# A change to a kernel

A Trainium2 kernel in Tile. Each change is traced through the code before it is run; then its result is given, and at the end why.

## The inputs

From the reference program:

~~~python
D_MODEL = 1024
BATCH = 1
SEQ = 512
DEPTH = 2
MIX_WIDTH = D_MODEL
S5_WIDTH = MIX_WIDTH // 2
S5_GROUP_DIM = 16
S5_GROUPS = S5_WIDTH // S5_GROUP_DIM
S5_STATE = 64
S5_DT_MIN = 1e-3
S5_DT_MAX = 1e-1
HG_WIDTH = MIX_WIDTH - S5_WIDTH
HG_HEADS = 4
HG_HEAD_DIM = HG_WIDTH // HG_HEADS
GLA_HEADS = 4
GLA_KEY_WIDTH = D_MODEL // 2
GLA_VALUE_WIDTH = D_MODEL
GLA_DK = GLA_KEY_WIDTH // GLA_HEADS
GLA_DV = GLA_VALUE_WIDTH // GLA_HEADS
GLA_GATE_RANK = 16
GLA_GATE_NORM = 16.0
CHUNK = 64
FFN_HIDDEN = -(-8 * D_MODEL // (3 * 256)) * 256
N_EVEN = (DEPTH + 1) // 2
N_ODD = DEPTH // 2
EVEN_IN = S5_WIDTH + 4 * HG_WIDTH
ODD_IN = 2 * GLA_KEY_WIDTH + 2 * GLA_VALUE_WIDTH
N_MOD = 6
EPS = 1e-6
kernel_name = "hybrid_s5_hgrn2_gla_adaln_block"
~~~

The reference program's inputs, by name, type and shape:

~~~text
x: float32 [1, 512, 1024]
c: float32 [1, 1024]
ada_w: float32 [2, 1024, 6144]
ada_b: float32 [2, 6144]
norm_mix_g: float32 [2, 1024]
norm_ffn_g: float32 [2, 1024]
ev_w_in: float32 [1, 1024, 2560]
ev_w_out: float32 [1, 1024, 1024]
s5_lam_re: float32 [1, 32, 64]
s5_lam_im: float32 [1, 32, 64]
s5_b_re: float32 [1, 32, 64, 16]
s5_b_im: float32 [1, 32, 64, 16]
s5_c_re: float32 [1, 32, 16, 64]
s5_c_im: float32 [1, 32, 16, 64]
s5_d: float32 [1, 512]
s5_log_step: float32 [1, 32]
s5_w_glu: float32 [1, 512, 512]
s5_b_glu: float32 [1, 512]
hg_lb_logits: float32 [3, 512]
hg_norm_g: float32 [1, 128]
od_w_in: float32 [1, 1024, 3072]
od_w_a1: float32 [1, 1024, 16]
od_w_a2: float32 [1, 16, 512]
od_b_a: float32 [1, 512]
gla_norm_g: float32 [1, 256]
od_w_out: float32 [1, 1024, 1024]
ffn_w1: float32 [2, 1024, 2816]
ffn_w3: float32 [2, 1024, 2816]
ffn_w2: float32 [2, 2816, 1024]
final_norm_g: float32 [1024]
~~~

## The kernel

This version passes the check below. Parts that the changes do not touch are left out, as marked.

~~~python
import math
from contextlib import ExitStack, nullcontext
import concourse.bass as bass
import concourse.tile as tile
from concourse import mybir
from concourse._compat import with_exitstack
F32 = mybir.dt.float32
F32R = mybir.dt.float32r
U32 = mybir.dt.uint32
U8 = mybir.dt.uint8
I32 = mybir.dt.int32
AF = mybir.ActivationFunctionType
ALU = mybir.AluOpType
AX = mybir.AxisListType
P = 128
D = 1024
T = 512
KT = D // P
NB = T // P
HID = 2816
S5W = 512
EPS = 1e-6
SLOTS = {"n": 4, "X": 4, "sc": 2, "r": 8, "s": 16, "t": 13}
TABLES = {
# ... lines 25 to 28 left out
TH = (slice(0, T // 2), slice(T // 2, T))
LEVELS = (1, 2, 4, 8, 16, 32, 64)
MAGIC = 12582912.0
TWO_PI = 6.2831850051879883
# ... lines 33 to 44 left out
):
# ... lines 46 to 48 left out
    cp = ctx.enter_context(tc.tile_pool(name="cp", bufs=1))
    wp = ctx.enter_context(tc.tile_pool(name="wp", bufs=3))
    xp = ctx.enter_context(tc.tile_pool(name="xp", bufs=1))
    hp = ctx.enter_context(tc.tile_pool(name="hp", bufs=2))
    tp = ctx.enter_context(tc.tile_pool(name="tp", bufs=1))
    ap = ctx.enter_context(tc.tile_pool(name="ap", bufs=2))
    sp = ctx.enter_context(tc.tile_pool(name="sp", bufs=4))
    pm = ctx.enter_context(tc.tile_pool(name="pm", bufs=4, space=bass.MemoryType.PSUM))
    pa = ctx.enter_context(tc.tile_pool(name="pa", bufs=2, space=bass.MemoryType.PSUM))
    def tt(name, tag, shape=(P, T), dtype=F32):
        return tp.tile(list(shape), dtype, tag=tag, name=name, bufs=SLOTS[tag])
    def sm(name, shape, dtype=F32, bufs=4):
        return sp.tile(list(shape), dtype, name=name, tag=name, bufs=bufs)
    def const(name, shape, dtype=F32):
        return cp.tile(list(shape), dtype, name=name, tag=name)
    def mm_ps(name, shape=(P, T)):
        return pm.tile(list(shape), F32, tag="mm", name=name)
    def ps_a(name, shape=(P, T)):
        return pa.tile(list(shape), F32, tag="a", name=name)
    def ps_b(name, shape=(P, T)):
        return pa.tile(list(shape), F32, tag="b", name=name)
    V, A, G, PE = nc.vector, nc.scalar, nc.gpsimd, nc.tensor
    def act(o, i, f, **kw):
        return A.activation(out=o, in_=i, func=f, **kw)
    table = {"set": None, "last": None}
    order = mybir.DependencyInfo(mybir.DependencyClass.NoSync, mybir.DependencyReason.DATA)
    def tact(o, i, f, **kw):
        def queue(new):
            if table["last"] is not None:
                tc.add_manual_dep(new.ins, table["last"].ins.name, order, reason="table sets in order")
            table["last"] = new
        if table["set"] != TABLES[f]:
            table["set"] = TABLES[f]
            queue(A.preload_act_table_set(TABLES[f]))
        ins = act(o, i, f, **kw)
        queue(ins)
        return ins
    def ttv(e, o, a, b, op):
        e.tensor_tensor(out=o, in0=a, in1=b, op=op)
    def tsv(e, o, a, s1, op0, s2=None, op1=None):
        if s2 is None:
            e.tensor_scalar(out=o, in0=a, scalar1=s1, scalar2=None, op0=op0)
        else:
            e.tensor_scalar(out=o, in0=a, scalar1=s1, scalar2=s2, op0=op0, op1=op1)
    def stt(o, a, s, b, op0, op1):
        V.scalar_tensor_tensor(out=o, in0=a, scalar=s, in1=b, op0=op0, op1=op1)
# ... lines 95 to 100 left out
    xin = hp.tile([P, NB, D], F32, tag="h", name="xin", bufs=2)
# ... lines 102 to 140 left out
    V.tensor_copy(out=cols2, in_=tps[:, 0:32])
# ... lines 142 to 144 left out
    V.tensor_copy(out=cols1, in_=tps[:, 0:P])
    def ada_loads():
        for l, pieces in later:
            n = 2 * len(pieces)
            r = P // n
            src = ada_w[l].rearrange("(k z r) n -> k r z n", z=2, r=r)
            for k in range(4 * n):
                wr = wp.tile([P, 2, T], F32, tag="ar", name=f"ar{l}{pieces[0]}{k}", bufs=2)
                for g in range(n):
                    c0 = pieces[g // 2] * D + g % 2 * T
                    nc.sync.dma_start(out=wr[g * r : g * r + r], in_=src[k, :, :, c0 : c0 + T])
                for j in range(2):
                    yield wr[:, j, :]
    def ada_run():
        loads = ada_loads()
        nxt = [next(loads) for _ in range(2)]
        for l, pieces in later:
            n = 2 * len(pieces)
            acc = ap.tile([P, T], F32, tag="acc", name=f"acc{l}{pieces[0]}", bufs=1)
# ... lines 164 to 189 left out
    def ada_steps():
        n, upto = pace
        for _ in range(n):
            if len(done) < 2 + upto:
                next(ada, None)
    def ada_need(*ps):
        while not done.issuperset(ps):
            next(ada)
    pace = [0, 0]
    xT = [xp.tile([P, T], F32, name=f"x{m}", tag=f"x{m}") for m in range(KT)]
    def wraw(src, nk, name, cols=P):
        raw = wp.tile([P, nk, cols], F32, tag="raw", name=f"raw_{name}", bufs=3)
        nc.sync.dma_start(out=raw, in_=src.rearrange("(k p) n -> p k n", p=P))
        return raw
    def wsplit(raw, nk, name, cols=P, e=nc.vector):
        hi = wp.tile([P, nk, cols], F32R, tag="whi", name=f"whi_{name}", bufs=3)
        act(hi, raw, AF.Copy)
        lo = wp.tile([P, nk, cols], F32R, tag="wlo", name=f"wlo_{name}", bufs=3)
        ttv(e, lo, raw, hi.bitcast(F32), ALU.subtract)
        return hi, lo
    def wload(src, nk, name, cols=P):
        w = wsplit(wraw(src, nk, name, cols), nk, name, cols)
        ada_steps()
        return w
    def split(e, src, name, th, tl):
        hi = tt(f"hi_{name}", th, dtype=F32R)
        lo = tt(f"lo_{name}", tl, dtype=F32R)
        act(hi, src, AF.Copy)
        ttv(e, lo, src, hi.bitcast(F32), ALU.subtract)
        return hi, lo
    def blocks(w, cols=slice(0, P)):
        return [tuple(z[:, k, cols] for z in w) for k in range(w[0].shape[1])]
    def proj(ps, ws, acts, ts=slice(0, T), ks=None):
        n = len(ws)
        for i, ((hi, lo), (ah, al)) in enumerate(zip(ws, acts, strict=True)):
            if ks and i not in ks:
                continue
            PE.matmul(ps, lhsT=hi, rhs=ah[:, ts], start=(i == 0), stop=False)
            PE.matmul(ps, lhsT=hi, rhs=al[:, ts], start=False, stop=False)
            ins = PE.matmul(ps, lhsT=lo, rhs=ah[:, ts], start=False, stop=(i == n - 1))
        return ins
    def proj_halves(todo, acts):
        for ts in TH:
            for ps, ws in todo:
                proj(ps[:, ts], ws, acts, ts)
    def proj_tok(src, acts, name):
        half = KT // 2
        ws = [wload(src[i * half * P : (i + 1) * half * P, :], half, f"{name}{i}", 2 * P) for i in range(2)]
        res = []
        for b0 in range(0, NB, 2):
            ps = mm_ps(f"{name}{b0}", (P, 2, 2 * P))
            for i in range(2):
                o = ps[:, i, :]
                s = slice((b0 + i) * P, (b0 + i + 1) * P)
                for k in range(KT):
# ... lines 245 to 248 left out
                    PE.matmul(o, lhsT=al[:, s], rhs=hi, start=False, stop=(k == KT - 1))
            res.append(ps)
        return res
    eps = const("eps", [P, 1])
    G.memset(eps, EPS)
    def inv_rms(name, ss, n, table=True):
        rs, t, v = (sm(f"{name}{i}", ss.shape) for i in ("rs", "nt", "nv"))
        if table:
            tact(rs, ss, AF.Sqrt, scale=1.0 / n, bias=eps)
        tsv(V, v, ss, 1.0 / n, ALU.mult, EPS, ALU.add)
        if table:
# ... lines 260 to 268 left out
    def norm_stats(name, z):
        ts, nb, pst, tag = TH[z], NB // 2, (ps_a, ps_b)[z], "nX"[z]
        sums = tt(f"na_{name}", tag, (P, 2, T // 2))
        for m in range(KT):
            sq = sums[:, m] if m < 2 else tt(f"nsq_{name}{m}", tag, (P, T // 2))
            act(sq, xT[m][:, ts], AF.Square)
            if 1 < m < KT - 1:
                i = int(m not in (2, 4))
                ttv(V if i and not z else G, sums[:, i], sums[:, i], sq, ALU.add)
        parts = [sums[:, 0], sums[:, 1], sq]
        ps = pst(f"nst_{name}", (P, nb + 1, P))
        rb, st = ps[:, 0:nb, :], ps[:, nb, 0:nb]
        for i, q in enumerate(parts):
            for b in range(nb):
                PE.matmul(st, lhsT=q[:, b * P : (b + 1) * P], rhs=eb[:, b, 0:nb],
# ... lines 284 to 286 left out
        for b in range(nb):
            tsv(V, dg[:, b, :], ident, rs[:, b : b + 1], ALU.mult)
            PE.matmul(rb[:, b, :], lhsT=ones, rhs=dg[:, b, :], start=True, stop=True)
        return rb.rearrange("p b t -> p (b t)")
    def norm_parts(name):
        hh = hp.tile([P, KT, T], F32R, tag="h", name=f"hhi_{name}", bufs=2)
        hl = hp.tile([P, KT, T], F32R, tag="h", name=f"hlo_{name}", bufs=2)
        return [(hh[:, m, :], hl[:, m, :]) for m in range(KT)]
    def norm_out(xn, parts, q, l, base, m):
        hh, hl = parts[m]
        gain, shift = gsc[:, q, m : m + 1], mod[:, l, base + m : base + m + 1]
        act(hh, xn, AF.Identity, scale=gain, bias=shift)
        t = tt(f"ht{l}{m}", "t")
        stt(t, xn, gain, hh.bitcast(F32), ALU.mult, ALU.subtract)
        tsv(V, hl, t, shift, ALU.add)
    def norm_mod(q, l, base, name, parts, z):
        ada_need((l, base // 8), (l, base // 8 + 1))
        rb = norm_stats(f"{name}{z}", z)
        ts = TH[z]
        for m in range(KT):
            hh, hl = (i[:, ts] for i in parts[m])
            shift = mod[:, l, base + m : base + m + 1]
            hf = tt(f"hf_{name}{z}{m}", "nX"[z], (P, T // 2))
            stt(hf, rb, gsc[:, q, m : m + 1], xT[m][:, ts], ALU.mult, ALU.mult)
            act(hh, hf, AF.Identity, bias=shift)
            stt(hl, hf, shift, hh.bitcast(F32), ALU.add, ALU.subtract)
    def ada_first_loads(half):
        tags = iter("s" * 15 + "n")
        ws = []
        for k in range(KT):
            for i in (1, 0):
                w = tt(f"ar0{i}{half}{k}", next(tags))
                nc.sync.dma_start(out=w, in_=ada_w[0, k * P : (k + 1) * P, i * D + half * T : i * D + half * T + T])
                ws.append(w)
        return ws
    def after(ins):
        return tc.issue_after(ins.ins) if ins is not None else nullcontext()
    def ada_first(half, ws, rows=(), fold=lambda: None):
# ... lines 325 to 338 left out
        rsb = tt(f"rsb{half}", "sc")[0:1, :]
        act(rsb, row, AF.Copy)
        with after(last if KT in rows else None):
            for m in range(4):
                PE.matmul(fp[:, m : m + 1], lhsT=acc[:, m * P : (m + 1) * P], rhs=ones[:, 0:1], start=True, stop=True)
            for m in range(4):
                ins = PE.matmul(fp[:, 4 + m : 5 + m], lhsT=rsb[:, m * P : (m + 1) * P], rhs=ones[0:1, 0:1],
                                start=True, stop=True)
        for i in range(2):
            c0 = i * 8 + half * 4
# ... lines 349 to 352 left out
        return ins, gsc_
    def residual(ps, m, l, i, ts=slice(0, T)):
        ada_need((l, i))
        gate = mod[:, l, 8 * i + m : 8 * i + m + 1]
        stt(xT[m][:, ts], ps, gate, xT[m][:, ts], ALU.mult, ALU.add)
    msk = const("msk", [P, len(LEVELS) * 64], U8)
    cidx = tt("cidx", "X", (P, P))
    nc.scalar.dma_start(out=cidx, in_=cst[:, P + 2 : 2 * P + 2])
    mrow = tt("mrow", "X", (P, len(LEVELS) * 64))
    nc.scalar.dma_start(out=mrow, in_=lmask)
    V.tensor_copy(out=msk, in_=mrow)
    def core(os, name, Q, K, cum, gs, vw, dv, tag, pst, nw):
        sc = tt(f"sc_{name}", "sc", (P, NB, P))
        ps = pst(f"dgp_{name}", (P, NB, P))
        for w in range(NB):
            s = slice(w * P, (w + 1) * P)
            PE.matmul(ps[:, w, :], lhsT=K[:, s], rhs=Q[:, s], start=True, stop=True)
        ttv(V, sc, ps, ident.unsqueeze(1).to_broadcast([P, NB, P]), ALU.mult)
        for li, b in enumerate(LEVELS):
            n = T // (2 * b)
            X = tt(f"X_{name}{b}", "X")
            xv, cv, qv, kv = (z.rearrange("p (n b) -> p n b", b=2 * b) for z in (X, cum, Q, K))
            tot = cv[:, :, b - 1 : b].to_broadcast([P, n, b])
            tact(xv[:, :, b:], cv[:, :, b:], AF.Exp, scale=gs)
            if b > 1:
                ttv(G, xv[:, :, :b], tot, cv[:, :, :b], ALU.subtract)
                tact(xv[:, :, :b], xv[:, :, :b], AF.Exp, scale=gs)
                ttv(V, xv[:, :, :b], xv[:, :, :b], kv[:, :, :b], ALU.mult)
            ttv(V, xv[:, :, b:], xv[:, :, b:], qv[:, :, b:], ALU.mult)
# ... lines 382 to 384 left out
            for w in range(NB):
                PE.matmul(
                    ps[:, w, :].rearrange("p (n b) -> p n b", b=b),
                    lhsT=(X if b > 1 else K)[:, w * P : (w + 1) * P],
                    rhs=xv[:, w * nb : (w + 1) * nb, b:], start=True, stop=True,
                )
            V.copy_predicated(
# ... lines 392 to 397 left out
        e0 = tt(f"e0_{name}", tag)
        tact(e0, cum, AF.Exp, scale=gs)
        el = sm("el", [P, NB])
        V.tensor_copy(out=el, in_=e0[:, P - 1 : T : P])
        ttv(G, e0, e0, Q, ALU.mult)
        kh = tt(f"kh_{name}", "X", (P, 3, P))
        c3 = cum[:, 0 : 3 * P].rearrange("p (w t) -> p w t", t=P)
        ttv(G, kh, c3[:, :, P - 1 : P].to_broadcast([P, 3, P]), c3, ALU.subtract)
        tact(kh, kh, AF.Exp, scale=gs)
        ttv(G, kh, kh, K[:, 0 : 3 * P].rearrange("p (w t) -> p w t", t=P), ALU.mult)
        yield
        ps = pst(f"kht_{name}", (P, 3, P))
        for w in range(3):
            PE.transpose(ps[:, w, :], kh[:, w, :], ident)
        kt = tt(f"kT_{name}", "X", (P, 3, P))
        act(kt, ps, AF.Copy)
        st = [None]
        for w in range(3):
            ps = pst(f"st_{name}{w}", (P, dv))
            PE.matmul(ps, lhsT=kt[:, w, :], rhs=vw(w), start=True, stop=True)
            if w * dv % (2 * P) == 0:
                S2 = sm("S", [P, 2 * P])
            S = S2[:, w * dv % (2 * P) :][:, 0:dv]
            if w == 0:
                V.tensor_copy(out=S, in_=ps)
            else:
                stt(S, st[w], el[:, w : w + 1], ps, ALU.mult, ALU.add)
            st.append(S)
        yield
        for w0 in range(0, NB, nw):
            po = pst(f"o_{name}{w0}", (P, nw, dv))
            for w in range(w0, w0 + nw):
                o = po[:, w - w0, :]
                PE.matmul(o, lhsT=sc[:, w, :], rhs=vw(w), start=True, stop=(w == 0))
                if w:
                    PE.matmul(o, lhsT=e0[:, w * P : (w + 1) * P], rhs=st[w], start=False, stop=True)
            os.append((po, range(w0, w0 + nw)))
    def in_step(*runs):
        runs = list(runs)
        while runs:
            runs = [r for r in runs if next(r, runs) is not runs]
    def head_out(name, os, gate, dv, rtag, pst, table):
        res = [tuple(tt(f"{i}_y_{name}{v}", rtag, dtype=F32R) for i in ("hi", "lo")) for v in range(dv // P)]
        def run():
            for po, ws in os:
                n = len(ws)
                ts = slice(ws[0] * P, (ws[-1] + 1) * P)
                ss = sm("ss", [P, n])
                y = tt(f"y_{name}{ws[0]}", "X", (P, n, dv))
                for i in range(n):
                    act(y[:, i, :], po[:, i, :], AF.Square, accum_out=ss[:, i : i + 1])
                rs = inv_rms("h", ss, dv, table)
                for i, w in enumerate(ws):
                    stt(y[:, i, :], po[:, i, :], rs[:, i : i + 1], gate(w), ALU.mult, ALU.mult)
                for v, (hi, lo) in enumerate(res):
                    ps = pst(f"yT_{name}{v}{ws[0]}", (P, n * P))
                    for i in range(n):
                        PE.transpose(ps[:, i * P : (i + 1) * P], y[:, i, v * P : (v + 1) * P], ident)
                    act(hi[:, ts], ps, AF.Copy)
                    ttv(V, lo[:, ts], ps, hi[:, ts].bitcast(F32), ALU.subtract)
                yield
        return res, run()
    def lower_bounds():
        lbm = const("lbm", [P, 12, 4])
        lg_ = [cols2[:, 16 + 4 * i : 20 + 4 * i] for i in range(3)]
        z = [lbm[:, i, :] for i in range(8)]
        ttv(V, z[0], lg_[0], lg_[1], ALU.max)
        ttv(V, z[0], z[0], lg_[2], ALU.max)
        for i in range(3):
            ttv(V, z[1 + i], lg_[i], z[0], ALU.subtract)
            tact(z[1 + i], z[1 + i], AF.Exp)
        ttv(V, z[4], z[1], z[2], ALU.add)
        ttv(V, z[4], z[4], z[3], ALU.add)
        V.reciprocal(out=z[4], in_=z[4])
# ... lines 472 to 476 left out
    def s5_params():
        A_, B_ = prow[:, 2, :], prow[:, 3, :]
        tact(lsrow, lsrow, AF.Exp)
        db = lsrow.unsqueeze(2).to_broadcast([16, 2, 64])
        for i in range(2):
            ttv(G, prow[:, 2 + i, :].rearrange("j (g p) -> j g p", g=2),
                prow[:, i, :].rearrange("j (g p) -> j g p", g=2), db, ALU.mult)
        ps = ps_b("pps")
        for i in range(4):
            PE.transpose(ps[:, i * 16 : (i + 1) * 16], prow[:, i, :], ident[0:16, 0:16])
        PE.transpose(ps[0:32, 64:80], drow, ident[0:16, 0:16])
        pc = const("pc", [P, 80])
        V.tensor_copy(out=pc[:, 0:64], in_=ps[:, 0:64])
        V.tensor_copy(out=pc[0:32, 64:80], in_=ps[0:32, 64:80])
        lr, li, a, b = (pc[:, i * 16 : (i + 1) * 16] for i in range(4))
        s = const("s5s", [P, 24, 16])
        n, r, sh, ch, sb, cm, ea, p, em, m, e1r, e1i, t0, t1, den, cr, ci, fr, rho, fh, fl, t2 = (s[:, i, :] for i in range(22))
        tact(ea, a, AF.Exp)
        tact(rho, a, AF.Exp, scale=4.0)
        lbs.append(lower_bounds())
        tsv(G, n, b, 1.0 / (2 * math.pi), ALU.mult, MAGIC, ALU.add)
        tsv(G, n, n, MAGIC, ALU.subtract)
        tsv(G, t0, n, PI2_A, ALU.mult)
        ttv(G, r, b, t0, ALU.subtract)
        tsv(G, t0, n, PI2_B, ALU.mult)
        ttv(G, r, r, t0, ALU.subtract)
        tsv(G, t0, n, PI2_C, ALU.mult)
        ttv(G, r, r, t0, ALU.subtract)
        tsv(G, fr, r, 4.0 / (2 * math.pi), ALU.mult)
        tsv(G, t2, fr, MAGIC, ALU.add, MAGIC, ALU.subtract)
        ttv(G, fr, fr, t2, ALU.subtract)
        fr_r = const("s5fr", [P, 16], F32R)
        G.tensor_copy(out=fr_r, in_=fr)
        G.tensor_copy(out=fh, in_=fr_r.bitcast(F32))
        ttv(G, fl, fr, fh, ALU.subtract)
        tact(sh, r, AF.Sin, scale=0.5)
        act(t1, r, AF.Abs)
        tact(ch, t1, AF.Sin, scale=-0.5, bias=hpic)
        ttv(V, sb, sh, ch, ALU.mult)
        tsv(V, sb, sb, 2.0, ALU.mult)
# ... lines 517 to 521 left out
        tsv(V, em, ea, -1.0, ALU.add)
        mk = const("s5mk", [P, 16], U32)
        act(t0, a, AF.Abs)
        tsv(V, mk, t0, 0.35, ALU.is_lt)
        V.copy_predicated(out=em, mask=mk, data=p)
# ... lines 527 to 533 left out
        V.reciprocal(out=den, in_=den)
# ... lines 535 to 539 left out
        ttv(V, t1, e1r, li, ALU.mult)
        ttv(V, t0, t0, t1, ALU.subtract)
        ttv(V, ci, t0, den, ALU.mult)
        L = const("s5L", [P, 2, 16, 5])
# ... lines 544 to 546 left out
        V.tensor_copy(out=L[:, 1, :, 1], in_=e1i)
        for k in range(2, 5):
            i, j = k // 2, k - k // 2
            ttv(V, t0, L[:, 0, :, i], L[:, 0, :, j], ALU.mult)
            ttv(V, t1, L[:, 1, :, i], L[:, 1, :, j], ALU.mult)
            ttv(V, L[:, 0, :, k], t0, t1, ALU.subtract)
            ttv(V, t0, L[:, 0, :, i], L[:, 1, :, j], ALU.mult)
            ttv(V, t1, L[:, 1, :, i], L[:, 0, :, j], ALU.mult)
            ttv(V, L[:, 1, :, k], t0, t1, ALU.add)
        return L, cr, ci, rho, fh, fl, pc
    def s5_in_out_loads():
        bn = wp.tile([P, 2, 16, 16], F32, tag="ar", name="bn", bufs=2)
        cn = wp.tile([P, 2, 4, 2, 64], F32, tag="ar", name="cn", bufs=2)
        for i, src in enumerate((s5_b_re, s5_b_im)):
            nc.sync.dma_start(out=bn[:, i], in_=src[0].rearrange("(j g) p h -> (g p) j h", g=2))
        for i, src in enumerate((s5_c_re, s5_c_im)):
            for g in range(2):
                nc.sync.dma_start(out=cn[:, i, :, g, :], in_=src[0].rearrange("(q g) h p -> (g h) q p", g=8))
        return [bn[:, i] for i in range(2)], cn
    def s5_in_out(prm, bn, cn):
# ... lines 567 to 569 left out
        for i in range(2):
            u = const(f"s5b{i}", [P, 16, 16])
            v = tt(f"bv{i}", "s", (P, 16, 16))
            ttv(G, u, bn[i], crb, ALU.mult)
            ttv(G, v, bn[1 - i], cib, ALU.mult)
            ttv(G, u, u, v, ALU.add if i else ALU.subtract)
            bb.append(u)
        Cc = const("s5c", [P, 2, 16, 16])
        for i in range(2):
            z = cn[:, i]
# ... lines 580 to 582 left out
            ps = ps.rearrange("p q j g h -> p (q j) g h")
            for g, hs in enumerate(halves):
                act(Cc[hs, i], ps[hs, :, g, :], AF.Copy, scale=1.0 - 2.0 * i)
        return bb, Cc
    def s5_mats(q):
        L, pc = prm[0], prm[6]
        bb, Cc = bc
        js = slice(q * 4, q * 4 + 4)
        def cmul(xr, xi, k0, neg, name):
            sh = [P, 4, 4, 16]
            xr, xi = (z.unsqueeze(2).to_broadcast(sh) for z in (xr, xi))
            lr, li = (L[:, z, js, k0 : k0 + 4].unsqueeze(3).to_broadcast(sh) for z in (0, 1))
            t = [tt(f"{name}{q}{z}", "s", (P, 2, 4, 4, 16)) for z in "ab"]
            ttv(G, t[0][:, 0], xr, lr, ALU.mult)
            ttv(G, t[0][:, 1], xi, li, ALU.mult)
            ttv(G, t[0][:, 0], t[0][:, 0], t[0][:, 1], ALU.add if neg else ALU.subtract)
            ttv(G, t[1][:, 0], xi, lr, ALU.mult)
            ttv(G, t[1][:, 1], xr, li, ALU.mult)
            ttv(G, t[1][:, 0], t[1][:, 0], t[1][:, 1], ALU.subtract if neg else ALU.add)
            dst = [tt(f"{name}d{q}{i}", "s", (P, 4, 4, 32)) for i in range(2)]
            for i in range(2):
                G.memset(dst[i], 0.0)
                for g, hs in enumerate(halves):
                    act(dst[i][hs, :, :, g * 16 : g * 16 + 16], t[i][hs, 0], AF.Copy)
            return [z.rearrange("p j k c -> p j (k c)") for z in dst]
        B = cmul(bb[0][:, js, :], bb[1][:, js, :], 0, False, "B")
        W = cmul(Cc[:, 0, js, :], Cc[:, 1, js, :], 1, True, "W")
        mp = ps_b(f"M{q}", (P, 4, 16))
        for j in range(4):
            for i in range(2):
                PE.matmul(mp[:, j, :], lhsT=B[i][:, j, :], rhs=Cc[:, i, q * 4 + j, :], start=(i == 0), stop=(i == 1))
        mv = sm("s5M", [P, 4, 2, 16], bufs=1)
        ttv(V, mv, mp.unsqueeze(2).to_broadcast([P, 4, 2, 16]),
            gpar.unsqueeze(1).unsqueeze(3).to_broadcast([P, 4, 2, 16]), ALU.mult)
        mv = mv.rearrange("p j g h -> p j (g h)")
        Km = tt(f"K{q}", "s", (P, 4, 4, 32))
        G.memset(Km, 0.0)
        dk = sm("dk", [32, 4, 32], bufs=1)
        ttv(V, dk, ident[0:32, 0:32].unsqueeze(1).to_broadcast([32, 4, 32]),
            pc[0:32, 64 + q * 4 : 68 + q * 4].unsqueeze(2).to_broadcast([32, 4, 32]), ALU.mult)
        ttv(V, dk, mv[0:32], dk, ALU.add)
        for k in range(4):
            for s in range(4 - k):
                r = 3 - s
                act(Km[32 * r : 32 * r + 32, :, s + k, :], dk if k == 0 else mv[32 * k : 32 * k + 32], AF.Copy)
        Wn = []
        for i in range(2):
            ps = ps_b(f"wnp{q}{i}", (P, 4, P))
            for j in range(4):
                PE.transpose(ps[:, j, :], B[i][:, j, :], ident)
            w = tt(f"wn{q}{i}", "s", (P, 4, P))
            act(w, ps, AF.Copy)
            Wn.append(w)
        return Km, Wn, W
    def s5_tables(q):
# ... lines 638 to 643 left out
        ttv(G, ph, fh[:, js].unsqueeze(2).to_broadcast(shp), cb, ALU.mult)
        tsv(V, cosT, ph, MAGIC, ALU.add, MAGIC, ALU.subtract)
        ttv(G, ph, ph, cosT, ALU.subtract)
        ttv(G, cosT, fl[:, js].unsqueeze(2).to_broadcast(shp), cb, ALU.mult)
        ttv(G, ph, ph, cosT, ALU.add)
        tsv(V, ph, ph, 0.5, ALU.min, -0.5, ALU.max)
        act(cosT, ph, AF.Abs)
        tact(cosT, cosT, AF.Sin, scale=-TWO_PI, bias=hpic)
        tact(ph, ph, AF.Sin, scale=TWO_PI)
        return cosT, ph
    def s5_block(q, uT, mats, rot):
        rho = prm[3]
        Km, Wn, (Wr, Wi) = mats
        cosT, sinT = rot
        shp = [P, 4, P]
        U = tt(f"U{q}", "X" if q < 3 else "s", (P, 4, P))
        for j in range(4):
            for s in range(4):
                r = 3 - s
                V.tensor_copy(out=U[32 * r : 32 * r + 32, j, :], in_=uT[32 * j : 32 * j + 32, s:T:4])
        vps = []
        for i in range(2):
            ps = ps_b(f"vps{q}{i}", (P, 4, P))
            for j in range(4):
                PE.matmul(ps[:, j, :], lhsT=Wn[i][:, j, :], rhs=U[:, j, :], start=True, stop=True)
            vps.append(ps)
        t = [tt(f"rz{q}{z}", "s", shp) for z in "abcd"]
        ttv(V, t[0], vps[0], cosT, ALU.mult)
        ttv(V, t[1], vps[1], sinT, ALU.mult)
        ttv(V, t[2], vps[1], cosT, ALU.mult)
        ttv(V, t[3], vps[0], sinT, ALU.mult)
        ttv(V, t[0], t[0], t[1], ALU.add)
        ttv(G, t[2], t[2], t[3], ALU.subtract)
        z = [t[1], t[3]]
        for i in range(2):
            for j in range(4):
                V.tensor_tensor_scan(
                    out=z[i][:, j, :], data0=rho[:, q * 4 + j : q * 4 + j + 1].to_broadcast([P, P]),
                    data1=t[2 * i][:, j, :], initial=0.0, op0=ALU.mult, op1=ALU.add)
        ttv(V, t[0], z[0], cosT, ALU.mult)
        ttv(G, t[2], z[1], sinT, ALU.mult)
        ttv(V, t[0], t[0], t[2], ALU.subtract)
        ttv(V, z[0], z[0], sinT, ALU.mult)
        ttv(G, z[1], z[1], cosT, ALU.mult)
        ttv(V, z[0], z[0], z[1], ALU.add)
        yp = ps_b(f"yp{q}", (P, 4, P))
        for j in range(4):
            PE.matmul(yp[:, j, :], lhsT=Km[:, j].rearrange("p t c -> p (t c)"), rhs=U[:, j, :], start=True, stop=False)
            PE.matmul(yp[:, j, 1:], lhsT=Wr[:, j, :], rhs=t[0][:, j, 0 : P - 1], start=False, stop=False)
            PE.matmul(yp[:, j, 1:], lhsT=Wi[:, j, :], rhs=z[0][:, j, 0 : P - 1], start=False, stop=True)
        yf = tt(f"yf{q}", "r")
        for j in range(4):
            for s in range(4):
                act(yf[32 * j : 32 * j + 32, s:T:4], yp[32 * s : 32 * s + 32, j, :], AF.Copy)
        return yf
    def s5_glu(yf):
        for y in yf:
            tact(y, y, AF.Gelu_apprx_tanh)
        wg = []
        for k in range(4):
            w = tt(f"wg{k}", "s")
            nc.sync.dma_start(out=w, in_=s5_w_glu[0, k * P : (k + 1) * P, :])
            wg.append(w)
        res = []
        for m in range(4):
            ps = mm_ps(f"glu{m}")
            for k in range(4):
                PE.matmul(ps, lhsT=wg[k][:, m * P : (m + 1) * P], rhs=yf[k], start=(k == 0), stop=(k == 3))
            y = tt(f"ys{m}", "s")
            tact(y, ps, AF.Sigmoid, bias=cols2[:, 12 + m : 13 + m])
            ttv(G, y, y, yf[m], ALU.mult)
            res.append(split(V, y, f"ys{m}", "s", "s"))
        return res
    def ffn(l, h, then):
        w1, w3, w2 = ffn_w1[l], ffn_w3[l], ffn_w2[l]
        nh = HID // P
        t0 = 0
        for part, n in enumerate((12, 10)):
            gs = []
            for t in range(t0, t0 + n):
                pace[:] = 2 * int(part > 0 or t > 1), 10
                cs_ = slice(t * P, (t + 1) * P)
                ups = []
                for i, w in ((1, w1), (3, w3)):
                    w = wload(w[:, cs_], KT, f"f{i}_{l}{t}")
                    ups.append(((mm_ps if t else (ps_a, ps_b)[i // 3])(f"f{i}_{l}{t}"), blocks(w)))
                    if t:
                        proj(*ups[-1], h)
                if not t:
                    proj_halves(ups, h)
                (pa_, _), (pb_, _) = ups
                g = tt(f"g{l}{t}", "n")
                tact(g, pa_, AF.Silu)
                ttv(V, g, g, pb_, ALU.mult)
                gs.append(split(V, g, f"g{l}{t}", "s", "t"))
            rows = slice(t0 * P, (t0 + n) * P)
            nm = KT - 2 * part
            for m in range(nm):
                ws = []
                for i in range(2):
                    r0 = (t0 + i * n // 2) * P
                    ws += blocks(wload(w2[r0 : r0 + n // 2 * P, m * P : (m + 1) * P], n // 2, f"c{l}{part}{m}{i}"))
                ps = mm_ps(f"f2_{l}{part}{m}")
                proj(ps, ws, gs)
                residual(ps, m, l, 5)
                if part:
                    then(m, None)
            t0 += n
        ws = []
        for k in range(0, n, 2):
            r0 = (t0 - n + k) * P
            raw = wp.tile([P, 2, 2 * P], F32, tag="raw", name=f"raw_d{l}{k}", bufs=3)
            nc.sync.dma_start(out=raw, in_=w2[r0 : r0 + 2 * P, nm * P :].rearrange("(k p) n -> p k n", p=P))
            w = split(V, raw.rearrange("p k n -> p (k n)"), f"d{l}{k}", *("rr" if k < 8 else "tt"))
            ws += [tuple(q[:, j * 2 * P : (j + 1) * 2 * P] for q in w) for j in range(2)]
        for z, ts in enumerate(TH):
            for m in range(nm, KT):
                ps = mm_ps(f"f2_{l}{m}{z}", (P, T // 2))
                c = slice((m - nm) * P, (m - nm + 1) * P)
                proj(ps, [tuple(q[:, c] for q in w) for w in ws], gs, ts)
                residual(ps, m, l, 5, ts)
                then(m, z)
    def out_first(w, ys, l):
        n = len(ys)
        for m in range(KT):
            ws = wload(w[0 : n * P, m * P : (m + 1) * P], n, f"o{l}{m}")
            ps = mm_ps(f"op{l}{m}")
            proj(ps, blocks(ws), ys)
            residual(ps, m, l, 2)
    def out_rest(w, ys, l, then):
        n = len(ys)
        ws = []
        for k in range(n):
            raw = wp.tile([P, D], F32, tag="raw", name=f"raw_or{l}{k}", bufs=3)
            nc.sync.dma_start(out=raw, in_=w[D - (n - k) * P : D - (n - k - 1) * P, :])
            ws.append([split(V, raw[:, i * T : (i + 1) * T], f"or{l}{k}{i}", "s", "s") for i in range(D // T)])
        for z, ts in enumerate(TH):
            for m in range(0, KT, 2):
                ps = mm_ps(f"or{l}{m}{z}", (P, 2, T // 2))
                for j in (m, m + 1):
                    c = slice(j * P % T, j * P % T + P)
                    proj(ps[:, j - m], [tuple(q[:, c] for q in ws[k][j * P // T]) for k in range(n)], ys, ts)
                for j in (m, m + 1):
                    residual(ps[:, j - m], j, l, 2, ts)
            then(KT - 1, z)
    def then_norm(q, l, base, name, res):
        res += norm_parts(name)
        def then(m, z):
            if m == KT - 1 and z is not None:
                norm_mod(q, l, base, name, res, z)
        return then
# ... lines 795 to 798 left out
    us = [win[:, q * P : (q + 1) * P] for q in range(4)]
    raw = [wraw(us[q], KT, f"u{q}") for q in range(2)]
    aw.append(ada_first_loads(1))
    raw.append(wraw(us[2], KT, "u2"))
    crow = tt("crow", "n", (32, 2, P))
    crow = {n: crow[0 : 8 * n, n // 4, :].rearrange("k (g p) -> k g p", g=n) for n in (2, 4)}
    for n in (2, 4):
        for g in range(n):
            nc.sync.dma_start(out=crow[n][:, g, :], in_=c.rearrange("o (k p) -> (o k) p", p=P // n))
    bcl = s5_in_out_loads()
    _, gsc0 = ada_first(0, aw[0])
    xn = hp.tile([P, NB, D], F32, tag="h", name="xn", bufs=2)
    xss = sm("xss", [P, NB])
    for b in range(NB):
        act(xn[:, b, :], xtok[b], AF.Square, accum_out=xss[:, b : b + 1])
    xrs = inv_rms("x", xss, D, False)
    for m in range(KT):
        ps = mm_ps(f"xps{m}")
        for b in range(NB):
            PE.transpose(ps[:, b * P : (b + 1) * P], xtok[b][:, m * P : (m + 1) * P], ident)
        act(xT[m], ps, AF.Copy)
    for b in range(NB):
        if b % 2:
            act(xn[:, b, :], xtok[b], AF.Copy, scale=xrs[:, b : b + 1])
        else:
            tsv(V, xn[:, b, :], xtok[b], xrs[:, b : b + 1], ALU.mult)
    h = norm_parts("m0")
    xns = []
    for m in range(KT):
        ps = (mm_ps if m < 4 else ps_b)(f"xnps{m}")
# ... lines 829 to 832 left out
        else:
            xns.append(tt(f"xnT{m}", "t"))
            act(xns[-1], ps, AF.Copy)
    ups = [mm_ps(f"u{q}") for q in range(4)]
    wu = [blocks(wsplit(raw[0], KT, "u0", e=G))]
    with after(gsc0):
        wu.append(blocks(wsplit(raw[1], KT, "u1", e=G)))
    second = range(4, KT)
    def u_part(q, ks):
        def run(ins):
            with after(ins):
                return proj(ups[q], wu[q], h, ks=ks)
        return run
    fold1, _ = ada_first(1, aw[1], {4: u_part(0, range(4)), KT: u_part(1, range(2))})
    raw.append(wraw(us[3], KT, "u3"))
    wu.append(blocks(wsplit(raw[2], KT, "u2")))
    for q in range(1, 3):
        u_part(q, range(2 if q == 1 else 0, 4))(fold1)
    bc = s5_in_out(prm, *bcl)
    for m in second:
        norm_out(xns[m - 4], h, 0, 0, 0, m)
    wu.append([])
    for i in range(2):
        w = split(V, raw[3][:, 4 * i : 4 * i + 4, :].rearrange("p k n -> p (k n)"), f"u3{i}", "t", "t")
        wu[3] += blocks([z.rearrange("p (k n) -> p k n", n=P) for z in w])
    u_part(3, range(4))(fold1)
    tps = ps_b("tps")
    for n in (2, 4):
        PE.transpose(tps[:, 8 * n : 16 * n], crow[n].rearrange("k g p -> k (g p)"), ident[0 : 8 * n, 0 : 8 * n])
        tact(conds[n], tps[:, 8 * n : 16 * n], AF.Silu)
    rot = [s5_tables(q) for q in range(4)]
    for q in range(4):
        proj(ups[q], wu[q], h, ks=second)
    ng = const("ng", [P, 2 * P])
    hng = ng[:, 0:P]
    nc.scalar.dma_start(out=hng, in_=hg_norm_g.partition_broadcast(P).rearrange("p o n -> p (o n)"))
    def tok_tiles(src, name, f, tag):
        os = [tt(f"{name}{i}s", tag, (P, 2, 2 * P)) for i in range(2)]
        f(os, proj_tok(src, h, name))
        return os
    def keep(os, pss):
        for o, ps in zip(os, pss):
            act(o, ps, AF.Copy)
    def hg_gate(os, pss):
        for o, ps in zip(os, pss):
            tact(o, ps, AF.Sigmoid)
            ttv(V, o, o, ps, ALU.mult)
            o4 = o.rearrange("p w (g n) -> p (w g) n", g=2)
            ttv(G, o4, o4, hng.unsqueeze(1).to_broadcast([P, 4, P]), ALU.mult)
    def hg_fq(hd):
        c0 = S5W + hd * P
        hi, lo = wload(win[:, c0 : c0 + P], KT, f"hq{hd}")
        psq = mm_ps(f"hq{hd}")
        proj(psq, blocks((hi, lo)), h)
        c0 = S5W + 512 + hd * P
        hi, lo = wload(win[:, c0 : c0 + P], KT, f"hf{hd}")
        ps = (ps_a if hd < 2 else mm_ps)(f"hf{hd}")
        proj(ps, blocks((hi, lo)), h)
        Q = tt(f"hq{hd}", "t")
        K = tt(f"hk{hd}", "t")
        lg = tt(f"lg{hd}", "t")
        tact(Q, psq, AF.Sigmoid)
        tact(lg, ps, AF.Sigmoid)
        tact(K, ps, AF.Sigmoid, scale=-1.0)
        ttv(V, Q, Q, psq, ALU.mult)
        tsv(V, K, K, oml[:, hd : hd + 1], ALU.mult)
        return Q, K, lg
    def hg_ln(hd, fq):
        tact(fq[2], fq[2], AF.Ln, scale=oml[:, hd : hd + 1], bias=lb[:, hd : hd + 1])
    def hg_v(pr):
        c0 = S5W + 2 * 512 + pr * 2 * P
        return tok_tiles(win[:, c0 : c0 + 2 * P], f"hv{pr}", keep, "t")
    def hg_g(pr):
        c0 = S5W + 3 * 512 + pr * 2 * P
        return tok_tiles(win[:, c0 : c0 + 2 * P], f"hg{pr}", hg_gate, "n")
    def hg_core(hd, os, fq, vt, pst):
        cs_ = slice((hd % 2) * P, (hd % 2 + 1) * P)
        return core(os, f"h{hd}", *fq, 1.0, lambda w: vt[w // 2][:, w % 2, cs_], P, "t", pst, 4 if hd < 2 else 2)
    def hg_out(hd, os, gt, pst):
        cs_ = slice((hd % 2) * P, (hd % 2 + 1) * P)
        return head_out(f"h{hd}", os, lambda w: gt[w // 2][:, w % 2, cs_], P, "r", pst, hd > 1)
    def hg_outs(*runs):
        in_step(*(r for _, r in runs))
        return sum((res for res, _ in runs), [])
    yfs = []
    heads = []
    mats = [s5_mats(0)]
    def s5_next():
        q = len(yfs)
        yfs.append(s5_block(q, ups[q], mats[q], rot[q]))
        if q < 3:
            mats.append(s5_mats(q + 1))
    os = [[] for _ in range(4)]
    pace[:] = 2, 3
    s5_next()
    fq0 = hg_fq(0)
    s5_next()
    v0 = hg_v(0)
    fq1 = hg_fq(1)
    s5_next()
    g0 = hg_g(0)
    hg_ln(0, fq0)
    hg_ln(1, fq1)
    in_step(hg_core(0, os[0], fq0, v0, ps_a), hg_core(1, os[1], fq1, v0, ps_a))
    s5_next()
    v1 = hg_v(1)
    fq2 = hg_fq(2)
    heads += hg_outs(hg_out(0, os[0], g0, ps_a), hg_out(1, os[1], g0, ps_a))
    fq3 = hg_fq(3)
    pace[0] = 8
    g1 = hg_g(1)
    ys = s5_glu(yfs)
    hg_ln(2, fq2)
    hg_ln(3, fq3)
    in_step(hg_core(2, os[2], fq2, v1, ps_a), hg_core(3, os[3], fq3, v1, ps_b))
    heads += hg_outs(hg_out(2, os[2], g1, ps_a), hg_out(3, os[3], g1, ps_b))
    out_first(ev_w_out[0], ys + heads[:2], 0)
    a1 = tt("a1", "X", (P, KT, 16))
    nc.sync.dma_start(out=a1, in_=od_w_a1[0].rearrange("(k p) n -> p k n", p=P))
    a1h = const("a1h", [P, KT, 16], F32R)
    a1l = const("a1l", [P, KT, 16], F32R)
    act(a1h, a1, AF.Copy)
    ttv(V, a1l, a1, a1h.bitcast(F32), ALU.subtract)
    a2 = tt("a2", "X", (16, 512))
    nc.sync.dma_start(out=a2, in_=od_w_a2[0])
    h = []
    out_rest(ev_w_out[0], heads[2:], 0, then_norm(1, 0, 24, "f0", h))
    h1 = []
    ffn(0, h, then_norm(2, 1, 0, "m1", h1))
    h = h1
    win = od_w_in[0]
    def gla_qk(hd, i):
        c0 = 512 * i + hd * P
        w = wload(win[:, c0 : c0 + P], KT, f"g{'qk'[i]}{hd}")
        return (mm_ps if hd or i else ps_b)(f"g{'qk'[i]}{hd}"), blocks(w)
    qk = [gla_qk(0, i) for i in range(2)]
    ps = ps_a("ga1")
    proj_halves([(ps[0:16, :], [(a1h[:, k, :], a1l[:, k, :]) for k in range(KT)])] + qk, h)
    ga = tt("ga", "X")
    V.tensor_copy(out=ga[0:16, :], in_=ps[0:16, :])
    gng = ng
    nc.scalar.dma_start(out=gng, in_=gla_norm_g.partition_broadcast(P).rearrange("p o n -> p (o n)"))
    def gla_gate(os, pss):
        for o, ps in zip(os, pss):
            tact(o, ps, AF.Silu)
            ttv(G, o, o, gng.unsqueeze(1).to_broadcast([P, 2, 2 * P]), ALU.mult)
    heads = []
    for hd in range(4):
        ps = mm_ps(f"ga2{hd}")
        PE.matmul(ps, lhsT=a2[:, hd * P : (hd + 1) * P], rhs=ga[0:16, :], start=True, stop=True)
        tag, pst = (("s", ps_b), ("t", ps_a))[hd % 2]
        zt = tt(f"gz{hd}", "n")
        lg = tt(f"glg{hd}", tag)
        bcol = cols2[:, 28 + hd : 29 + hd]
        act(lg, ps, AF.Abs, bias=bcol)
        tsv(V, zt, ps, bcol, ALU.add, 0.0, ALU.min)
        tact(lg, lg, AF.Exp, scale=-1.0)
        tact(lg, lg, AF.Ln, bias=1.0)
        ttv(G, lg, zt, lg, ALU.subtract)
        Q, K = (tt(f"g{i}{hd}", tag) for i in "qk")
        for i, z in enumerate((Q, K)):
            ps, w = qk[i] if hd == 0 else gla_qk(hd, i)
            if hd:
                proj(ps, w, h)
            act(z, ps, AF.Copy, scale=(P ** -0.5, 1.0)[i])
        c0 = 1024 + hd * 256
        vt = tok_tiles(win[:, c0 : c0 + 2 * P], f"gv{hd}", keep, tag)
        c0 = 2048 + hd * 256
        gt = tok_tiles(win[:, c0 : c0 + 2 * P], f"gr{hd}", gla_gate, tag)
        os = []
        in_step(core(os, f"g{hd}", Q, K, lg, 1.0 / 16.0, lambda w, vt=vt: vt[w // 2][:, w % 2, :], 2 * P, tag, pst, 2))
        if hd == 3:
            out_first(od_w_out[0], heads, 1)
        heads += hg_outs(head_out(f"g{hd}", os, lambda w, gt=gt: gt[w // 2][:, w % 2, :], 2 * P, "r" if hd < 2 else tag, pst, hd == 3))
    h = []
    out_rest(od_w_out[0], heads[6:], 1, then_norm(3, 1, 24, "f1", h))
    fg = [tt(f"fg{i}", "X") for i in range(2)]
    for i in range(2):
        nc.sync.dma_start(out=fg[i], in_=final_norm_g[i * T : (i + 1) * T].partition_broadcast(P))
    fss = const("fss", [P, KT, NB])
    fin = {}
    def finish(m, z):
        if "x" not in fin:
            fin["x"] = hp.tile([P, NB, D], F32, tag="h", name="xfin", bufs=2)
        bs = range(NB) if z is None else range(z * NB // 2, (z + 1) * NB // 2)
        n, s = len(bs), slice(bs[0], bs[-1] + 1)
        ps = ps_a(f"fin{m}{z}", (P, n, P))
        for i, b in enumerate(bs):
            PE.transpose(ps[:, i, :], xT[m][:, b * P : (b + 1) * P], ident)
        sq = tt(f"fsq{m}{z}", "n", (P, n, P))
        g = fg[m // 4][:, m % 4 * P : m % 4 * P + P]
        if m < KT - 1 or z is None:
            ttv(V, fin["x"][:, s, m * P : (m + 1) * P], ps, g.unsqueeze(1).to_broadcast([P, n, P]), ALU.mult)
            act(sq, ps, AF.Square)
            V.tensor_reduce(out=fss[:, m, s], in_=sq, op=ALU.add, axis=AX.X)
            return
        for i, b in enumerate(bs):
            act(sq[:, i, :], ps[:, i, :], AF.Square, accum_out=fss[:, m, b : b + 1])
        ss = sm("fs", [P, n])
        V.tensor_reduce(out=ss, in_=fss[:, :, s].rearrange("p m b -> p b m"), op=ALU.add, axis=AX.X)
        rs = inv_rms("f", ss, D)
        for i, b in enumerate(bs):
            ob = wp.tile([P, D], F32, tag=("raw", "ar")[z], name=f"ob{b}", bufs=3 - z)
            q = (nc.sync, nc.scalar)[i % 2 * z]
            for c in (slice(0, D // 2), slice(D // 2, m * P)):
                xb = fin["x"][:, b, c]
                if c.start or not z and i:
                    act(ob[:, c], xb, AF.Copy, scale=rs[:, i : i + 1])
                else:
                    tsv(V, ob[:, c], xb, rs[:, i : i + 1], ALU.mult)
# ... lines 1043 to 1048 left out
_INS = ['x', 'c', 'ada_w', 'ada_b', 'norm_mix_g', 'norm_ffn_g', 'ev_w_in', 'ev_w_out',
        's5_lam_re', 's5_lam_im', 's5_b_re', 's5_b_im', 's5_c_re', 's5_c_im', 's5_d', 's5_log_step',
        's5_w_glu', 's5_b_glu', 'hg_lb_logits', 'hg_norm_g', 'od_w_in', 'od_w_a1', 'od_w_a2', 'od_b_a',
        'gla_norm_g', 'od_w_out', 'ffn_w1', 'ffn_w3', 'ffn_w2', 'final_norm_g']
def _constants():
    import numpy as np
    p = np.arange(P)
    cst = np.zeros((P, 2 * P + 2), np.float32)
    cst[:, 0:P] = np.eye(P)
    cst[:, P] = (p // 16) % 2 == 0
    cst[:, P + 1] = (p // 16) % 2 == 1
    cst[:, P + 2 :] = p[None, :]
    cols = np.arange(64)
    lm = [((p[:, None] // (2 * b) == cols[None, :] // b) & (p[:, None] % (2 * b) < b)) for b in LEVELS]
    return cst, np.concatenate(lm, axis=1).astype(np.float32)
def kernel(**inputs):
# ... lines 1065 to 1072 left out
    for name, a in named:
        arrays[f"in_{name}_dram"] = a
        args.append(nc.dram_tensor(f"in_{name}_dram", a.shape, mybir.dt.from_np(a.dtype), kind="ExternalInput").ap())
    args.append(nc.dram_tensor("out_dram", (1, T, D), F32, kind="ExternalOutput").ap())
    with tile.TileContext(nc, schedule_with_timeline_sim=True) as tc:
        trunk(tc, *args)
    r = run_bass_kernel_spmd(nc, [arrays], core_ids=[0])
    return r.results[0]["out_dram"]
~~~

## The check

Each version is built for the chip and then run in the instruction-level simulator with its race detector on. The run must end, and the outputs must be finite and agree with the reference within bounds. A version can fail by a data race, a semaphore race, a deadlock, NaN or inf, wrong values, a read of memory that it has not written, or a refusal by the build. The simulator fills memory that was never written with NaN and refuses most reads of bytes that still belong to an earlier tile. Tile gives a tile its slot at its first write; tiles of one tag take their slots in the order in which the code first writes them, while other ready work may be reordered; a deadlock over slots is found when the kernel is built.

## Change 1, to the kernel above

~~~diff
--- before.py
+++ after.py
@@ -697,18 +697,15 @@
                 act(yf[32 * j : 32 * j + 32, s:T:4], yp[32 * s : 32 * s + 32, j, :], AF.Copy)
         return yf
     def s5_glu(yf):
-        for y in yf:
-            tact(y, y, AF.Gelu_apprx_tanh)
         wg = []
-        for k in range(4):
-            w = tt(f"wg{k}", "s")
-            nc.sync.dma_start(out=w, in_=s5_w_glu[0, k * P : (k + 1) * P, :])
-            wg.append(w)
+        for i in range(2):
+            w = wsplit(wraw(s5_w_glu[0, i * 2 * P : (i + 1) * 2 * P, :], 2, f"wg{i}", T), 2, f"wg{i}", T, V)
+            wg += [tuple(z[:, k, :] for z in w) for k in range(2)]
+        yr = [split(V, y, f"yr{k}", "s", "s") for k, y in enumerate(yf)]
         res = []
         for m in range(4):
             ps = mm_ps(f"glu{m}")
-            for k in range(4):
-                PE.matmul(ps, lhsT=wg[k][:, m * P : (m + 1) * P], rhs=yf[k], start=(k == 0), stop=(k == 3))
+            proj(ps, [tuple(z[:, m * P : (m + 1) * P] for z in w) for w in wg], yr)
             y = tt(f"ys{m}", "s")
             tact(y, ps, AF.Sigmoid, bias=cols2[:, 12 + m : 13 + m])
             ttv(G, y, y, yf[m], ALU.mult)
@@ -922,8 +919,11 @@
         yfs.append(s5_block(q, ups[q], mats[q], rot[q]))
         if q < 3:
             mats.append(s5_mats(q + 1))
+    def gelu():
+        for y in yfs:
+            tact(y, y, AF.Gelu_apprx_tanh)
     os = [[] for _ in range(4)]
-    pace[:] = 2, 3
+    pace[:] = 3, 3
     s5_next()
     fq0 = hg_fq(0)
     s5_next()
@@ -938,6 +938,7 @@
     v1 = hg_v(1)
     fq2 = hg_fq(2)
     heads += hg_outs(hg_out(0, os[0], g0, ps_a), hg_out(1, os[1], g0, ps_a))
+    gelu()
     fq3 = hg_fq(3)
     pace[0] = 8
     g1 = hg_g(1)
@@ -949,12 +950,15 @@
     out_first(ev_w_out[0], ys + heads[:2], 0)
     a1 = tt("a1", "X", (P, KT, 16))
     nc.sync.dma_start(out=a1, in_=od_w_a1[0].rearrange("(k p) n -> p k n", p=P))
-    a1h = const("a1h", [P, KT, 16], F32R)
-    a1l = const("a1l", [P, KT, 16], F32R)
-    act(a1h, a1, AF.Copy)
-    ttv(V, a1l, a1, a1h.bitcast(F32), ALU.subtract)
-    a2 = tt("a2", "X", (16, 512))
-    nc.sync.dma_start(out=a2, in_=od_w_a2[0])
+    a1r = const("a1r", [P, KT, 32], F32R)
+    act(a1r[:, :, 0:16], a1, AF.Copy)
+    ttv(V, a1r[:, :, 16:32], a1, a1r[:, :, 0:16].bitcast(F32), ALU.subtract)
+    a2 = tt("a2", "n", (96, 512))
+    for i in range(6):
+        nc.sync.dma_start(out=a2[16 * i : 16 * i + 16, :], in_=od_w_a2[0])
+    a2r = tt("a2r", "X", (96, 512), F32R)
+    act(a2r, a2, AF.Copy)
+    ttv(V, a2r[64:96, :], a2[64:96, :], a2r[64:96, :].bitcast(F32), ALU.subtract)
     h = []
     out_rest(ev_w_out[0], heads[2:], 0, then_norm(1, 0, 24, "f0", h))
     h1 = []
@@ -967,9 +971,16 @@
         return (mm_ps if hd or i else ps_b)(f"g{'qk'[i]}{hd}"), blocks(w)
     qk = [gla_qk(0, i) for i in range(2)]
     ps = ps_a("ga1")
-    proj_halves([(ps[0:16, :], [(a1h[:, k, :], a1l[:, k, :]) for k in range(KT)])] + qk, h)
-    ga = tt("ga", "X")
-    V.tensor_copy(out=ga[0:16, :], in_=ps[0:16, :])
+    for ts in TH:
+        for k in range(KT):
+            for i, z in enumerate(h[k]):
+                PE.matmul(ps[0:32, ts], lhsT=a1r[:, k, :], rhs=z[:, ts], start=(k + i == 0), stop=(k + i == KT))
+        for p, ws in qk:
+            proj(p[:, ts], ws, h, ts)
+    ga = tt("ga", "X", dtype=F32R)
+    for i in (0, 64):
+        act(ga[i : i + 32, :], ps[0:32, :], AF.Copy)
+    ttv(V, ga[32:64, :], ps[0:32, :], ga[0:32, :].bitcast(F32), ALU.subtract)
     gng = ng
     nc.scalar.dma_start(out=gng, in_=gla_norm_g.partition_broadcast(P).rearrange("p o n -> p (o n)"))
     def gla_gate(os, pss):
@@ -979,7 +990,7 @@
     heads = []
     for hd in range(4):
         ps = mm_ps(f"ga2{hd}")
-        PE.matmul(ps, lhsT=a2[:, hd * P : (hd + 1) * P], rhs=ga[0:16, :], start=True, stop=True)
+        PE.matmul(ps, lhsT=a2r[:, hd * P : (hd + 1) * P], rhs=ga[0:96, :], start=True, stop=True)
         tag, pst = (("s", ps_b), ("t", ps_a))[hd % 2]
         zt = tt(f"gz{hd}", "n")
         lg = tt(f"glg{hd}", tag)
~~~

### Trace

1. Diff, in order.
 - `s5_glu`: the Gelu loop leaves. GLU weights go through `wsplit(wraw(...), 2, ..., T, V)` (tags raw, whi, wlo). New `yr` takes eight "s" tiles. Each matmul becomes `proj`, three F32R products.
 - `gelu()` is a new function, called after heads 0 and 1 and before `hg_fq(3)`. `pace` goes from 2 to 3.
 - `a1h`/`a1l` become one const `a1r` [P, 8, 32]. `a2` becomes (96, 512) in tag "n", filled by six DMAs. `a2r` (96, 512) F32R is in tag "X".
 - The ga1 projection gives 32 PSUM rows. `ga` is F32R with 96 rows used.
 - The ga2 matmul contracts over 96 rows.

2. Weight shapes. `s5_w_glu[0, 0:256, :]` is 256 x 512, rearranged to [128, 2, 512]. That is 4096 bytes a partition, the same as the usual [P, 8, 128] raw, whi and wlo tiles, so the tag maxima stay. `wsplit`'s signature is `(raw, nk, name, cols=P, e=...)`, so T and V land on cols and e. `wg` gets `z[:, k, :]` for k = 0, 1 in two trips: four pairs of [P, 512]. `yr` has four pairs, so `zip(..., strict=True)` holds, and `i == n - 1` stops at 3. Every operand is F32R, written by `act` or `ttv`.

3. Do raw/whi/wlo (three slots each) block? Two wg pairs stay live until m = 3's `proj`. Inside `s5_glu` no other `wload` runs. `hg_g(1)` before it used two, freed by its own matmuls. `out_first` afterwards finds a third slot, and the others come free with GLU matmuls written earlier. Closed.

4. Tag "s", 16 slots. Before: wg 4, ys 4, splits 8, exactly 16. Now: yr 8, ys 4, splits 8, which is 20. Does the 17th first write wait on something later?
 - By number: yr 1 to 8; ys0, hi, lo 9 to 11; ys1 12 to 14; ys2 15, hi 16.
 - lo_ys2 is 17th and needs a release; ys0 is free after its split, which came earlier. ys3 (18th) takes ys1's slot.
 - hi_ys3 (19th) takes ys2's slot, free once lo_ys2 is written.
 - lo_ys3 (20th): live are yr 8, six results, ys3 and hi_ys3, 16 in all. The yr tiles' last reader is m = 3's `proj`, whose result the Sigmoid into ys3 already reads. So yr slots release without lo_ys3.
 No cycle. The S5 tiles in "s" end with block 3, written earlier. After GLU eight remain as `ys`; `out_rest` needs 2 x 2 x 2 = 8 more, which fits.

5. Moved Gelu. `yfs` has four entries after the fourth `s5_next()`, which precedes `v1`. `gelu()` comes after that, so all yf are written. Then `split(V, y, ...)` and `ttv(G, y, y, yf[m], ...)` read the Gelu result, as RAW dependencies that Tile tracks. `tact` chains table users in code order: Gelu, then fq3's Sigmoids, both behind earlier code only. Tag "r": yf 4 plus heads 0/1's 4 fill 8; heads 2/3 wait for yf's last reads in `s5_glu`, written earlier. The table set is chosen by `TABLES[f]` on each call, so the switch is preloaded.

6. `pace` 3: `ada_steps` only takes more `next(ada, None)` per `wload`, capped by `len(done) < 2 + upto` with the same `upto` of 3. Each `ada_need` still finishes what is due. The body of `ada_run` is partly left out; where its group end allocates cannot be traced. That remains unknown, and no printed line makes it a fault.

7. `a1r`: 8 x 32 x 4 = 1024 bytes, equal to the two 512-byte consts removed. Columns 0:16 are hi. Columns 16:32 are a1 minus `a1r[:, :, 0:16].bitcast(F32)`, a same-width bitcast of a slice, as with `hi[:, ts].bitcast(F32)`. Both parts are written before the ga1 matmuls read all 32.

8. `a2`: six DMAs fill rows 0:16 to 80:96, so all 96 are written. In "n" (four slots) g0 and g1 hold two each; a2 waits for g0, whose readers, heads 0/1, are earlier. It is released after the act and subtract, so norm's "n" tiles follow. `a2r` replaces `a2` as the long-lived "X" tile, with `ga` still the other, so cores keep two X slots as before. The subtract on 64:96 has both SBUF inputs starting at partition 64: same quadrant. It reads and writes the same elements in place, after the act.

9. ga1 accumulation. `start=(k + i == 0)` is true only for k = 0, i = 0. `stop=(k + i == KT)` is true only for k = 7, i = 1 (8). Middle: k = 3, i = 1 gives neither. Does the second half's start hurt the first half, in the same bank? The Trainium skill (PSUM) says the clear takes bits, not data; the first half is already complete, so its sums remain. The q and k groups lie in other tiles and so other banks. `h[k]` is the (hi, lo) pair of [P, T] F32R.

10. `ga` rows: 0:32 and 64:96 by ACT from `ps[0:32]`, 32:64 by V as ps minus hi. V has one PSUM input and one SBUF input, both at partition 0; the output moves by a quadrant, a 32-aligned start. The skill's limit is one PSUM tensor input for a Vector instruction, and this keeps it. The ACT write to 64:96 is 32 partitions. The matmul reads 0:96, all written.

11. Does the 96-row product give a2 times ga? Call ps rows A (a1 hi part) and B (a1 lo part). Rows 0:32: a2hi(Ahi + Bhi). Rows 32:64: a2hi(Alo + Blo). Rows 64:96: a2lo(Ahi + Bhi). Row 16i + j of a2 is a2[j], so A and B both meet the same a2 row. The sum is (a2)(A + B) less only lo times lo. Correct. 96 rows from partition 0 with M = 128, N = 512 fit one bank.

12. Names: `for p, ws in qk` overwrites neither `P` nor `ps`; `ps` remains ga1's tile until `ga` has been written. `proj_halves` is still used by `ffn`.

13. Weighing: no printed line gives a race, unwritten read or slot cycle. The riskiest new access is lo_ys3, the 20th "s" tile over 16 slots, closed by m = 3's `proj` preceding it. Second is the three-block `ga`, closed by its three writes. What remains is the unseen part of `ada_run` under the faster pace. The forecast is that it passes.

Verdict before the run: it passes the check (chance of passing: 85 in 100).

### Result

The version passed the check.

## Why change 1 passed

A near version deadlocked:

~~~text
DeadlockException: Deadlock detected!
Tile hi_yr0_2633 (needed by I-2635, InstActivation from kernel.py::72) is waiting for a slot of tag 'r' of pool 'tp' (bufs=8); all of that tag's slots are held by hi_y_h00_2283, hi_y_h10_2285, lo_y_h00_2284, lo_y_h10_2286, yf0_898, yf1_1142, yf2_1507, yf3_2053.
Tile whi_o03_3174 (needed by I-3175, InstActivation from kernel.py::72) is waiting for a slot of tag 'whi' of pool 'wp' (bufs=3); all of that tag's slots are held by whi_o00_3080, whi_o01_3122, whi_o02_3148.
[cut]
~~~

From that version to this one:

~~~diff
--- before.py
+++ after.py
@@ -698,12 +698,9 @@
         return yf
     def s5_glu(yf):
-        for y in yf:
-            tact(y, y, AF.Gelu_apprx_tanh)
         wg = []
-        for k in range(4):
-            w = tt(f"wg{k}", "s")
-            nc.sync.dma_start(out=w, in_=s5_w_glu[0, k * P : (k + 1) * P, :])
-            wg.append(split(G, w, f"wg{k}", "s", "s"))
-        yr = [split(V, y, f"yr{k}", "r", "r") for k, y in enumerate(yf)]
+        for i in range(2):
+            w = wsplit(wraw(s5_w_glu[0, i * 2 * P : (i + 1) * 2 * P, :], 2, f"wg{i}", T), 2, f"wg{i}", T, V)
+            wg += [tuple(z[:, k, :] for z in w) for k in range(2)]
+        yr = [split(V, y, f"yr{k}", "s", "s") for k, y in enumerate(yf)]
         res = []
         for m in range(4):
@@ -923,6 +920,9 @@
         if q < 3:
             mats.append(s5_mats(q + 1))
+    def gelu():
+        for y in yfs:
+            tact(y, y, AF.Gelu_apprx_tanh)
     os = [[] for _ in range(4)]
-    pace[:] = 2, 3
+    pace[:] = 3, 3
     s5_next()
     fq0 = hg_fq(0)
@@ -939,4 +939,5 @@
     fq2 = hg_fq(2)
     heads += hg_outs(hg_out(0, os[0], g0, ps_a), hg_out(1, os[1], g0, ps_a))
+    gelu()
     fq3 = hg_fq(3)
     pace[0] = 8
~~~

The tightest place is the slots around `s5_glu`. Each `yf` tile is read last by `ttv(G, y, y, yf[m], ALU.mult)`, which needs the Sigmoid of a `proj` over all four `yr` pairs. So no `yr` tile may wait for a `yf` slot.

The near version wrote `split(V, y, f"yr{k}", "r", "r")`. The message shows the eight "r" slots held by four `yf` tiles and the four `hi_y`/`lo_y` tiles of heads 0 and 1. Those head tiles are read by `out_first`, which comes after the GLU. `hi_yr0` can therefore never be written. The `whi_o03` wait is likely downstream: its three holders belong to `out_first`, whose sums also need `ys`.

Here `yr` is in "s". Whether that alone would do was not run: the near version also split `wg` into eight "s" tiles, and eight more would fill all 16 before `ys0`, which would then wait for the `proj` of m = 3. `wsplit(wraw(...))` moves the weights to `whi`/`wlo`, two of three slots. "s" then takes eight `yr` and twelve `ys` tiles; the 20th, `lo_ys3`, waits only for tiles read by code written before it. The deciding rule, that a slot comes free only after the last access, shows in the message.

The trace in hindsight. Step 4 decided it, with step 3: eight `yr` plus `ys` and its splits make 20 "s" tiles, and releases 17 to 20 all rest on earlier reads. Step 5 holds the count that sank the near version, four `yf` plus four head tiles filling the 8 slots of "r", though it is used there only for heads 2 and 3. Step 6 rested on the left-out body of `ada_run`, and step 4's claim that the S5 tiles end with block 3 partly on the left-out lines of `s5_tables`; the pass settles both for the build and simulator. It also supports the 96-row sum of step 11 and the `ga` copies of step 10 there, not on a chip.

To carry over. When a change adds split copies of tiles to a tag with fixed slots, list that tag's holders at each new tile's first write and, where they fill all the slots, check that at least one holder's last read does not depend on the new tile.
